# A change to a kernel

A Trainium2 kernel in raw Bass. Each change is traced through the code before it is run; then its result is given, and at the end why.

## The inputs

From the reference program:

~~~python
D_MODEL = 1024
BATCH = 1
SEQ = 1024
DEPTH = 1
DEC_BATCH = 8
DEC_SEQ = 4
PAST_LEN = 8192
PAGE_SIZE = 128
MIX_WIDTH = D_MODEL
POOL_WIDTH = MIX_WIDTH // 2
CONV_WIDTH = MIX_WIDTH - POOL_WIDTH
POOL_WINDOWS = (2, 4, 8, 16)
N_POOL_GROUPS = len(POOL_WINDOWS)
POOL_GROUP = POOL_WIDTH // N_POOL_GROUPS
POOL_STATE = max(POOL_WINDOWS) - 1
CONV_KERNEL = 31
CONV_STATE = CONV_KERNEL - 1
N_IN = POOL_WIDTH + 2 * CONV_WIDTH
PEER_HEADS = 8
PEER_KEY_DIM = 256
PEER_HALF = PEER_KEY_DIM // 2
N_KEYS = 128
N_EXPERTS = N_KEYS * N_KEYS
PEER_TOPK = 16
PEER_BLOCK = 128
N_MOD = 6
EPS = 1e-6
kernel_name = 'hybrid_pool_conformer_peer_adaln_step'
_drawn_inputs = setup_inputs
def setup_inputs(seed: int = 0) -> dict:
    key = jax.random.key(seed)
    ks = jax.random.split(key, 24)
    f32 = jnp.float32
    nrm = lambda k, shp, s: (jax.random.normal(k, shp, f32) * s).astype(f32)
    D = D_MODEL
    return {
        'x_prompt': nrm(ks[0], (BATCH, SEQ, D), 1.0),
        'x_sample': nrm(ks[1], (DEC_BATCH, DEC_SEQ, D), 1.0),
        'state_pool': nrm(ks[2], (DEPTH, DEC_BATCH, POOL_STATE, POOL_WIDTH), 1.0),
        'state_conv': nrm(ks[3], (DEPTH, DEC_BATCH, CONV_STATE, CONV_WIDTH), 0.5),
        'c_prompt': nrm(ks[4], (BATCH, D), 1.0),
        'c_sample': nrm(ks[5], (DEC_BATCH, D), 1.0),
        'w_ada': nrm(ks[6], (DEPTH, D, N_MOD * D), 0.5 * D ** -0.5),
        'b_ada': nrm(ks[7], (DEPTH, N_MOD * D), 0.02),
        'g_norm1': 1.0 + nrm(ks[8], (DEPTH, D), 0.05),
        'g_norm2': 1.0 + nrm(ks[9], (DEPTH, D), 0.05),
        'w_in': nrm(ks[10], (DEPTH, D, N_IN), D ** -0.5),
        'b_in': nrm(ks[11], (DEPTH, N_IN), 0.02),
        'w_pool': nrm(ks[12], (DEPTH, N_POOL_GROUPS, POOL_GROUP, POOL_GROUP), POOL_GROUP ** -0.5),
        'pool_scale': 1.0 + nrm(ks[13], (DEPTH, POOL_WIDTH), 0.1),
        'conv_w': nrm(ks[14], (DEPTH, CONV_KERNEL, 1, CONV_WIDTH), CONV_KERNEL ** -0.5),
        'conv_b': nrm(ks[15], (DEPTH, CONV_WIDTH), 0.02),
        'ln_g': 1.0 + nrm(ks[16], (DEPTH, CONV_WIDTH), 0.05),
        'ln_b': nrm(ks[17], (DEPTH, CONV_WIDTH), 0.02),
        'w_out': nrm(ks[18], (DEPTH, MIX_WIDTH, D), MIX_WIDTH ** -0.5),
        'b_out': nrm(ks[19], (DEPTH, D), 0.02),
        'w_query': nrm(ks[20], (DEPTH, D, PEER_HEADS * PEER_KEY_DIM), D ** -0.5),
        'sub_keys': nrm(ks[21], (DEPTH, PEER_HEADS, 2, N_KEYS, PEER_HALF), PEER_HALF ** -0.5),
        'u_table': nrm(ks[22], (DEPTH, N_EXPERTS, D), D ** -0.5),
        'v_table': nrm(ks[23], (DEPTH, N_EXPERTS, D), PEER_HEADS ** -0.5),
        'g_final': 1.0 + nrm(jax.random.fold_in(key, 99), (D,), 0.05),
    }
def setup_inputs(seed=0):
    import zlib
    import numpy as np
    out = dict(_drawn_inputs(seed))
    spreads = {}
    factors = {'g_norm2': 4.178,
     'b_in': 2.816,
     'pool_scale': 2.735,
     'conv_b': 8.0,
     'ln_g': 6.482,
     'ln_b': 21.447,
     'b_out': 6.887}
    for name, (base, spread) in spreads.items():
        noise = np.random.default_rng([zlib.crc32(name.encode()), seed]).standard_normal(out[name].shape)
        drawn = base * np.exp(spread * noise) if base else spread * noise
        out[name] = __import__('jax').numpy.asarray(drawn.astype(out[name].dtype))
    for name, factor in factors.items():
        out[name] = (out[name] * factor).astype(out[name].dtype)
    return out
~~~

## The kernel

This version passes the check below. Parts that the changes do not touch are left out, as marked.

~~~python
from contextlib import ExitStack
import concourse.bass as bass
from concourse import mybir
F32 = mybir.dt.float32
U32 = mybir.dt.uint32
ALU = mybir.AluOpType
ACT = mybir.ActivationFunctionType
AX = mybir.AxisListType.X
P = 128
D = 1024
KC = D // P
T = 1024
# ... lines 13 to 15 left out
S = NS * TS
# ... lines 17 to 30 left out
NCH = P // CH
# ... lines 32 to 34 left out
PARTS = 4
PK = H * K // PARTS
PIECES = 6
# ... lines 38 to 52 left out
def group_tiles(g):
    out = [("in", g, m, h) for m in range(3) for h in range(2)]
    out += [("out", g, n, i, h) for n in range(len(PASSES[g])) for i in range(2) for h in range(2)]
    return out + [("q", g, q, h) for q in range(PARTS) for h in range(2)]
# ... lines 57 to 74 left out
SCORES += [(part, b) for bs in GROUPS[1:] for part in range(PARTS) for b in bs]
SCORE_NO = {x: i for i, x in enumerate(SCORES)}
TOPS = [(part, b) for b in range(NB + 1) for part in range(PARTS)]
TOP_NO = {x: i for i, x in enumerate(TOPS)}
def query_steps(g):
    out = []
    for part in range(PARTS):
# ... lines 82 to 85 left out
        out.append(("s", part, bs[-1]))
# ... lines 87 to 89 left out
def top_steps(todo):
    out = []
    for i, x in enumerate(todo):
        was = todo[i - 1:i]
        out += [("top", *x, j) for j in range(first_piece(x[1]), 1)] + [("exp", *w) for w in was]
        out += [("top", *x, j) for j in range(max(1, first_piece(x[1])), 3)] + [("nrm", *w) for w in was]
        half = [(w[1], w[0] // 2) for w in was if w[0] % 2 and w != (1, SB)]
        out += [("turn", *h) for h in half] + [("top", *x, 3)] + [("turned", *h) for h in half] + [("top", *x, 4), ("top", *x, 5)]
    b = todo[-1][1]
    return out + [("gap", 1), ("exp", *todo[-1]), ("turn", b, 1), ("gap", 1), ("nrm", *todo[-1]), ("gap", 1), ("turned", b, 1)]
def mixer_steps(g):
# ... lines 101 to 110 left out
    for n, bl in enumerate(PASSES[g]):
# ... lines 112 to 114 left out
        for b in bl:
            if b != SB:
                out += [("gap", 1), ("norm", b)]
        out += [("gap", 2)] + [("turn2", b) for b in bl if b != SB]
        if SB in bl:
            out += [("gap", 3), ("norm", SB), ("gap", 2), ("turn2", SB)]
# ... lines 121 to 123 left out
def lay_out():
    slots = [[] for _ in range((NB + 1) * NCH)]
    load = [0] * len(slots)
    scored = {}
    def cost(i):
        if i[0] in COST_BLOCK:
            return COST_BLOCK[i[0]] * sum(rows(b) for b in GROUPS[i[1]]) / P
        return COST.get(i[0], 0) / (2 if i[0] == "q" and i[2] == SB else 1)
    def fill(items, at, room):
        last = at
        for i in items:
            if i[0] == "gap":
                at = max(at, last + i[1])
                continue
            if i[0] == "s":
                at = max(at, scored.get("last", 0) + 2)
            while load[at] >= (9 if at < LAG else room):
                if LAG <= at < NCH:
                    load[at + 1] += load[at] - room
                at += 1
            slots[at].append(i)
            load[at] += cost(i)
            last = at
            if i[0] == "s":
                scored["last"], scored[i[1:]] = at, at + 1
                for h in range(2):
                    slots[at + h].append(("best", *i[1:], h))
        return at
    def spread(items, s0, s1):
        n = sum(1 for i in items if i[0] == "top")
        at, last = float(s0), s0
        for i in items:
            if i[0] == "gap":
                at = max(at, last + i[1])
                continue
            if i[0] == "top" and i[3] == first_piece(i[2]) and i[1:3] in scored:
                at = max(at, scored[i[1:3]] + 1)
            last = int(at)
            if i[0] == "turn" and (last - V_LAG) % LAG > LAG - 5:
                last = at = last + LAG - (last - V_LAG) % LAG
            slots[last].append(i)
            if i[0] == "top":
                step, left = max(s1 - at, 1) / n, PIECES - 1 - i[3]
                if i[1] == 0 and left:
                    step = min(step, max(NCH * i[2] - 4 - at, 0) / left) if i[2] else step
                at += step
                n -= 1
        return last
    at = 5
    for g in range(1, NG):
        steps = mixer_steps(g) + [("gap", 1)] + query_steps(g)
# ... lines 175 to 181 stand in the diff
        last = spread(top_steps([(part, b) for part in range(PARTS)]), max(last, 24 + 30 * (b - 1)), min(24 + 30 * b, NB * NCH - 3))
    return slots
def build(nc, x_prompt, x_sample, state_pool, state_conv, c_prompt, c_sample, w_ada, b_ada, g_norm1, g_norm2,
          w_in, b_in, w_pool, pool_scale, conv_w, conv_b, ln_g, ln_b, w_out, b_out, w_query, sub_keys,
          u_table, v_table, g_final, y_prompt, y_sample, pool_prompt, conv_prompt, pool_sample, conv_sample):
    x1_dram = nc.dram_tensor("x1_scratch", [NT, D], F32, kind="Internal").ap()
    h2_dram = nc.dram_tensor("h2_scratch", [NB + 1, P, D], F32, kind="Internal").ap()
    mod_dram = nc.dram_tensor("mod_scratch", [12, P, P], F32, kind="Internal").ap()
    with ExitStack() as ctx:
        def sb(name, shape, dt=F32):
            return ctx.enter_context(nc.sbuf_tensor(name, shape, dt))
        def sem(name):
            return ctx.enter_context(nc.semaphore(name))
        ps = [ctx.enter_context(nc.psum_tensor(f"bank{i}", [P, HALF], F32)) for i in range(8)]
        acc = ps[0:2]
        PAIR = ((2, 3), (4, 5))
        PROJ = (4, 5, 2, 3)
        ident = sb("ident", [P, P])
        mean_w = sb("mean_w", [P, P])
        ones1 = sb("ones1", [1, P])
        eps_c = sb("eps_c", [P, 1])
        sel = sb("sel", [P, S])
        iota = sb("iota", [P, K])
        inv = sb("inv", [P, G, 16])
        par = sb("par", [P, 36])
        bi, cb, lg, lb, psc, g1t = (par[:, a:z] for a, z in ((0, 12), (12, 16), (16, 20), (20, 24), (24, 28), (28, 36)))
        cw = sb("cw", [P, CK, G])
        modt = sb("modt", [P, 2, KC, NR])
        keyt = sb("keyt", [P, 2 * H, NKEY])
        wpn = sb("wpn", [P, G, P])
        wpw = sb("wpw", [P, G, P])
        gt1 = sb("gt1", [P, D])
        mod2 = sb("mod2", [P, 4, D])
        S2, A2, GT2 = range(3)
        gfin = mod2[:, 3]
        wring = sb("wring", [P, 2, HK, HALF])
        hbuf = sb("hbuf", [P, KC * MAXN])
        h1t = hbuf[:, :].rearrange("p (k n) -> p k n", k=KC)
        sq, rs = h1t[:, 0:G], h1t[:, G]
        bout = hbuf[0:1, KC * MAXN - D:KC * MAXN]
        mixt = sb("mixt", [P, 2 * G, MAXN])
        h2t = [hbuf[:, i * D:(i + 1) * D].rearrange("p (k t) -> p k t", k=KC) for i in range(3)]
        h2t.append(hbuf[:, 3 * D:3 * D + KC * S].rearrange("p (k t) -> p k t", k=KC))
        st_out = hbuf[0:S, 0:4 * GW].rearrange("p (s n) -> p s n", s=4)
        new_rows = hbuf[:, 4 * GW:4 * GW + 2 * G * S].rearrange("p (a g t) -> p a g t", a=2, g=G)
        BX = PS - 1
        box_a = mixt[:, 0:G, 0:BX + MAXP]
        box_b = hbuf[:, 0:3 * (BX + MAXP)].rearrange("p (g n) -> p g n", g=3)
        BS0, BS1 = 3 * (BX + MAXP), 3 * (BX + MAXP) + G * NS * (BX + TS)
        box_as = hbuf[:, BS0:BS1].rearrange("p (g b n) -> p g b n", g=G, b=NS)
        box_bs = hbuf[:, BS1:BS1 + 3 * NS * (BX + TS)].rearrange("p (g b n) -> p g b n", g=3, b=NS)
        zc = sb("zc", [P, G, CS + MAXP])
# ... lines 234 to 248 left out
        tops = sb("tops", [P, PARTS, 2, 4 * K])
# ... lines 250 to 261 left out
        gate = sb("gate", [P, RING, H, K])
# ... lines 263 to 270 left out
        s_two = dring[:, :, :].rearrange("p (i a) k -> p i a k", i=2)
        act_x = sb("act_x", [P, 2, 4, XW])
        xflat = act_x[:, :, :, :].rearrange("p a j c -> p (a j c)")
        bada = xflat[:, 0:12 * P].rearrange("p (n c) -> p n c", n=12)
        g2q = xflat[:, 12 * P:14 * P].rearrange("p (n c) -> p n c", n=2)
        more = [v_ring[:, 2 * i:2 * i + 2, :].rearrange("p a (b n) -> p (a b) n", n=HALF) for i in range(2)]
        ct = y[:, 0:KC * S].rearrange("p (k r) -> p k r", k=KC)
        modst = y[:, KC * S:KC * S + 2 * P].rearrange("p (n c) -> p n c", n=2)
        more += [r[:, a:a + 2, :].rearrange("p a (b n) -> p (a b) n", n=HALF) for r, a in ((u_ring, 0), (u_ring, 2), (u_ring, 4), (v_ring, 4))]
        more += [s_mem[:, :, :, :].rearrange("p s a m -> p s (a m)")]
        more += [m.rearrange("p a (b n) -> p (a b) n", n=HALF) for m in (h2[:, :, :], mod2[:, GT2:GT2 + 2, :])]
        places = [wring[:, 0], wring[:, 1]] + more
        krow = v_ring[:, 4:6, :].rearrange("p a (b k) -> p (a b) k", k=P)
        s0 = v_ring[:, 4:6, :].rearrange("p a (b c k) -> p (a b) c k", b=2, k=P)
        diag0 = u_ring[:, :, :].rearrange("p a (b k) -> p (a b) k", k=P)
        csil, prow, cwrow = h2[0:NR, 1, :], h2[0:36, 0, 0:P], h2[0:CK * G, 0, P:2 * P]
        sprow, scrow = xr[0:NS * PS, 1, 0:GW], xr[0:NS * CS // 2, 0, :].rearrange("p (h n) -> p h n", h=2)
        def diag_at(g, c, j):
            d = c * CK + j
            if g == 0:
                d %= DIAGS0
                return diag0[:, d] if d < 32 else dring[:, d - 32]
            return dring[:, d % 8]
        NQ = 8
        DIAGS0 = 40
        PE_CONV = 1
        def batch_no(g, c, q):
            return (g * G + c - (G - PE_CONV if g else 0)) * NQ + q
        def batch_freed(g, c, q):
            if g == 0:
                first = c * CK + q * 4
                last = min(first + 4, (c + 1) * CK) - 1
                if last < DIAGS0:
                    return 0
                return (last - DIAGS0) // CK * NQ + (last - DIAGS0) % CK // 4 + 1
            first = c * CK + q * 4
            last = min(first + 4, (c + 1) * CK) - 1
            if last < 8:
                return batch_no(g, 0, 0)
            return batch_no(g, (last - 8) // CK, (last - 8) % CK // 4) + 1
        c_in, par_in, wp_in, key_in, bada_in, g2_in, gfin_in = (
            sem(n) for n in ("c_in", "par_in", "wp_in", "key_in", "bada_in", "g2_in", "gfin_in"))
        w_at = [sem(f"w_at{i}") for i in range(len(places))]
        xr_in = [sem(f"xr_in{i}") for i in range(2)]
        bout0_in, gt1_in, mod2_in = (sem(n) for n in ("bout0_in", "gt1_in", "mod2_in"))
        bout_in, gt1s_in, mod2s_in, gt2_in, h2_in, y_in = (
            sem(n) for n in ("bout_in", "gt1s_in", "mod2s_in", "gt2_in", "h2_in", "y_in"))
        u_in = [sem(f"u_in{i}") for i in range(NU)]
        v_in = [sem(f"v_in{i}") for i in range(NV)]
        mod_stored = [sem(f"mod_stored{i}") for i in range(2)]
        mod_last = sem("mod_last")
        x1_stored = [sem(f"x1_stored{i}") for i in range(2)]
        h2_stored = [sem(f"h2_stored{i}") for i in range(2)]
        st_stored, y_stored = sem("st_stored"), sem("y_stored")
        const_ready, csil_ready, ct_ps, ct_ready, par_ps, par_ready, key_ps, key_ready, wp_ready = (
            sem(n) for n in ("const_ready", "csil_ready", "ct_ps", "ct_ready", "par_ps", "par_ready", "key_ps", "key_ready", "wp_ready"))
        mod_ps, mod_taken, modt_ps, modt_ready = (sem(n) for n in ("mod_ps", "mod_taken", "modt_ps", "modt_ready"))
        bada_zero, x_zero = sem("bada_zero"), sem("x_zero")
        xss, xstd, xn_ready, xt_ps, xt_taken, xs_ready = (
            sem(n) for n in ("xss", "xstd", "xn_ready", "xt_ps", "xt_taken", "xs_ready"))
        proj_ps, sig_ready, glu_done, hp_ready = (sem(n) for n in ("proj_ps", "sig_ready", "glu_done", "hp_ready"))
        diag_ready, diag_used, conv_taken, box_ready, pool_ps, pool_taken, head_ready = (
            sem(n) for n in ("diag_ready", "diag_used", "conv_taken", "box_ready", "pool_ps", "pool_taken", "head_ready"))
        mean_ps, xc_ready, sq_ready, var_ps, lnstd_ready, yn_ready, cm_ready = (
            sem(n) for n in ("mean_ps", "xc_ready", "sq_ready", "var_ps", "lnstd_ready", "yn_ready", "cm_ready"))
        zs_ps, zs_ready, new_ready, st_ps, st_ready = (sem(n) for n in ("zs_ps", "zs_ready", "new_ready", "st_ps", "st_ready"))
        mix_ps, x1_ready, ss_done, std_done, h2_ready, h2_ps, h2t_ready = (
            sem(n) for n in ("mix_ps", "x1_ready", "ss_done", "std_done", "h2_ready", "h2_ps", "h2t_ready"))
        out_used, q_used, q_ps, qt_ready, s_ps, s_taken, s_used, top_ready, exp_ready, found = (
            sem(n) for n in ("out_used", "q_used", "q_ps", "qt_ready", "s_ps", "s_taken", "s_used", "top_ready", "exp_ready", "found"))
        eidt_ps, eidt_ready, fold_ready, s0_used = sem("eidt_ps"), sem("eidt_ready"), sem("fold_ready"), sem("s0_used")
        u_free, v_free, gel_ready, act_ready, act_ps, act_taken, x_ready, acc_free, fin_ss, fin_std, y_ready = (
            sem(n) for n in ("u_free", "v_free", "gel_ready", "act_ready", "act_ps", "act_taken", "x_ready", "acc_free", "fin_ss", "fin_std", "y_ready"))
        steps = lay_out()
        DVE_LAG = 1
        SPREAD_AT = (0, 1)
        turned = [sum(1 for s_ in range(V_LAG + LAG * i) for step in steps[s_] if step[0] == "turn") for i in range(2 * NB)]
        turned.append(2 * NB + 1)
        def halves(s):
            return min(max((s - V_LAG) // LAG + 1, 0), 2 * NB)
        def v_chunk(s):
            return divmod(s - V_LAG, NCH) if 0 <= s - V_LAG < NB * NCH else None
        def s_at(part, b):
            return s_two[:, SCORE_NO[part, b] % 2] if b > 1 else s_mem[:, part] if b else s0[:, part]
        TOP_MEM = {2: 4, 3: 0, 4: 1, 5: 2, 6: 3, 7: 4, SB: 0}
        def best(part, b):
            if b < 2:
                return sv[:, :, :], si[:, :, :]
            q = TOP_MEM[b]
            m = tops[:, part] if q == 4 else s_mem[:, q].rearrange("p a m -> p (a m)").rearrange("p (r v k) -> p r v k", r=PARTS, v=2)[:, part]
            return m[:, 0].rearrange("p (a k) -> p a k", a=4), m[:, 1].bitcast(U32).rearrange("p (a k) -> p a k", a=4)
        def norm_tile(b):
            return h2[:, b] if b < 2 else xr_at("x1", b)[0:rows(b)]
        def cols(b):
            i = GROUPS[GROUP_OF[b]].index(b)
            return i * P, rows(b)
        def h2_cols(b):
            return h2t[3] if b == SB else h2t[GROUPS[GROUP_OF[b]].index(b)]
        def pair(b):
            return PAIR[GROUPS[GROUP_OF[b]].index(b) % 2]
        def q_bank(b):
            return ps[2 + GROUPS[GROUP_OF[b]].index(b)]
        def prompt_cols(g):
            return P * sum(1 for b in GROUPS[g] if b < NB)
        def all_cols(g):
            return sum(rows(b) for b in GROUPS[g])
        def tile_used(i):
            t = TILES[i]
# ... lines 379 to 393 left out
        for s_, todo in enumerate(steps):
            for step in todo:
# ... lines 396 to 398 left out
                elif kind == "x":
                    transfers[s_].append(("xr", XNO["x", step[1]] + 2))
                elif kind == "in" and step[2:] == (2, 1, G - 1):
                    transfers[s_].append(("bout", step[1]))
                elif kind == "add":
                    transfers[s_ + 1].append(("x1", step[1]))
                    if step[1] == LAST:
                        transfers[s_ + 1].append(("gt1",))
                elif kind == "norm":
                    transfers[s_ + 2].append(("h2", step[1]))
                    if step[1] == LAST:
                        transfers[s_ + 2].append(("mod2",))
                elif kind == "turn2" and step[1] < LAST:
                    transfers[s_ + 1].append(("xr", XNO["x1", step[1]] + 2))
                elif kind == "state_out":
                    transfers[s_ + 1].append(("state", step[1]))
        transfers[12].append(("mod",))
# ... lines 416 to 556 left out
                    xr_load(3)
                elif i == TILE_NO["q", 0, 2, 1]:
                    x1_store(0)
                    x1_store(1)
                    xr_load(4)
                    xr_load(5)
            sp.dma_start(pool_sample[0, :, 0:PS - TS, :], state_pool[0, :, TS:PS, :]).then_inc(st_stored, 16)
            sp.dma_start(conv_sample[0, :, 0:CS - TS, :], state_conv[0, :, TS:CS, :]).then_inc(st_stored, 16)
            for s, todo in enumerate(transfers):
                for t in todo:
                    if t[0] == "xr":
                        xr_load(t[1])
                    elif t[0] == "bout":
                        bout_load(t[1])
                    elif t[0] == "x1":
                        x1_store(t[1])
                    elif t[0] == "h2":
                        h2_store(t[1])
                    elif t[0] == "state":
                        state_store(t[1])
                    elif t[0] == "gt1":
                        sample_gt1()
                    elif t[0] == "mod2":
                        sample_mod2()
                    elif t[0] == "mod":
                        last_modulations()
                p = s // NCH
                if s % NCH == NCH - 2 and 0 < p < NB:
                    h2_load(p + 1)
                if s % NCH == V_LAG + 3 and 0 < p < NB:
                    y_store(p - 1)
                    y_load(p)
            y_store(LAST)
            sp.wait_ge(x1_stored[SB % 2], 16 * (SB // 2 + 1))
            for j in range(TS):
                sp.dma_start(y[j * S:j * S + NS, :], x1_dram[T:NT, :].rearrange("(r j) d -> j r d", j=TS)[j]).then_inc(y_in, 16)
                sp.dma_start(mod2[j * S:j * S + NS, GT2].rearrange("p (n j c) -> p n j c", n=2, j=4),
                             mod_dram[10:12].rearrange("n (j q) c -> q n j c", q=S)[1:NR]).then_inc(gt2_in, 16)
            sp.wait_ge(y_ready, NB + 1)
            for j in range(TS):
                sp.dma_start(y_sample[:, j, :], y[j * S:j * S + NS, :]).then_inc(y_stored, 16)
            sp.wait_ge(y_stored, NB * 16 + TS * 16)
            sp.wait_ge(st_stored, 16 * (4 + 2 * NS))
        @block.gpsimd
        def _(pool):
            pool.memset(bada[:, :, :], 0.0)
            pool.memset(g2q[:, :, :], 0.0)
            pool.drain().then_inc(bada_zero, 1)
            pool.memset(ident[:, :], 0.0)
            pool.drain()
            pool.affine_select(out=ident[:, :], in_=ident[:, :], compare_op=ALU.not_equal, fill=1.0, base=0,
                               pattern=[[-1, P]], channel_multiplier=1)
            pool.memset(eps_c[:, :], EPS)
            pool.memset(ones1[:, :], 1.0)
            pool.memset(ct[:, :, :], 0.0)
            pool.memset(mean_w[:, :], 1.0 / GW)
            pool.memset(zp[:, :, 0:PS], 0.0)
            pool.memset(zc[:, :, 0:CS], 0.0)
            pool.memset(sel[:, :], 0.0)
            pool.memset(act_w[:, :], 0.0)
            for g, w in enumerate(WIN):
                for t in range(16):
                    pool.memset(inv[:, g, t:t + 1], w / min(t + 1, w))
            for k in range(K):
                pool.memset(iota[:, k:k + 1], float(k))
            for q in range(4):
                pool.drain()
                pool.affine_select(out=sel[:, :], in_=sel[:, :], compare_op=ALU.not_equal, fill=1.0, base=-q * S,
                                   pattern=[[-1, S]], channel_multiplier=1)
            pool.drain().then_inc(const_ready, 1)
            def first_boxes():
                pool.wait_ge(hp_ready, G)
                a, b, z, n = box_a, box_b, zp, BX + prompt_cols(0)
                pool.tensor_tensor(a[:, :, 0:n], z[:, :, 1:n + 1], z[:, :, 0:n], ALU.add)
                pool.drain()
                pool.tensor_tensor(b[:, :, 2:n], a[:, 1:4, 2:n], a[:, 1:4, 0:n - 2], ALU.add)
                pool.drain()
                pool.tensor_tensor(a[:, 2:4, 6:n], b[:, 1:3, 6:n], b[:, 1:3, 2:n - 4], ALU.add)
                pool.drain()
                pool.tensor_tensor(b[:, 2:3, 14:n], a[:, 3:4, 14:n], a[:, 3:4, 6:n - 8], ALU.add)
                pool.drain()
                for w, k in ((box_a, 0), (box_b, 1)):
                    m = w[:, 0:3:2, BX:BX + 16]
                    last = pool.tensor_tensor(m, m, inv[:, k:k + 3:2, :], ALU.mult)
                last.then_inc(box_ready, 1)
            pool.wait_ge(proj_ps, projected_at(0, 2, G - 1))
            pool.dma_start(bout, b_out).then_inc(bout0_in, 16)
            first_boxes()
            for n in range(4, 10):
                pool.wait_ge(mod_taken, n + 1)
                pool.dma_start(mod_dram[n], modst[:, n % 2]).then_inc(mod_stored[n % 2], 16)
                if n % 2:
                    for i in range(2):
                        pool.wait_ge(mod_stored[i], 16 * (n // 2 - 1))
                    out, ready = {5: (gt1[:, :], gt1_in), 7: (mod2[:, S2], mod2_in), 9: (mod2[:, A2], mod2_in)}[n]
                    mod_row(pool, out, n // 2, 0, P, ready)
            def u_fetch(b, k):
                n = b * P + k
                if k % PK == 0:
                    if b < NB:
                        pool.wait_ge(found, TOP_NO[k // PK, b] + 1)
                    else:
                        pool.wait_ge(fold_ready, 1)
                if n >= NU:
                    pool.wait_ge(u_free, n - NU + 1)
                col = eid[:, b % RING, k:k + 1] if b < NB else eids[:, k:k + 1]
                pool.indirect_dma_start(u_ring[:, n % NU], None, u_table[0], bass.IndirectOffsetOnAxis(ap=col, axis=0)
                                        ).then_inc(u_in[n % NU], 16)
# ... lines 665 to 700 left out
        def _(act):
            act.wait_ge(c_in, 32)
            act.activation(csil, csil, ACT.Silu).then_inc(csil_ready, 1)
            def diagonals(g, c, q):
                if g == NG - 1 and c == 0 and q == 0:
                    act.wait_ge(s_used, PARTS * len(GROUPS[1]))
# ... lines 707 to 784 left out
            def take_scores(part, b):
                act.wait_ge(s_ps, SCORE_NO[part, b] + 1)
                if SCORE_NO[part, b] >= 2 * PARTS + 2:
                    act.wait_ge(s_used, SCORE_NO[part, b] - 2 * PARTS - 1)
# ... lines 789 to 807 left out
            def spread(b, i):
                act.wait_ge(act_taken, 2 * b + i // 2 + 1)
                if b == 0 and i == 0:
                    act.wait_ge(x_zero, 1)
                n = b * P + S * i
                if n >= 2 * S:
                    act.wait_ge(v_free, n - S)
                spots = act_x[:, i % 2, :, XB:XB + 8 * S].rearrange("p j (r c) -> p j r c", c=S)
                if b < NB:
                    src = actt[:, :].rearrange("p (j a q) -> p j a q", j=4, a=2)[:, :, :, 8 * (i % 2):8 * (i % 2) + 8]
                    act.activation(spots[0:HK2, :, :, 0], src[0:HK2, :, 0], ACT.Copy)
                    act.activation(spots[HK2:P, :, :, 16], src[HK2:P, :, 1], ACT.Copy).then_inc(x_ready, 1)
                else:
                    act.activation(spots[HK2:P, :, :, 16], spots[HK2:P, :, :, 17], ACT.Copy)
                    act.activation(spots[:, :, :, 0], actt[:, 0:S].rearrange("p (r j) -> p j r", j=TS), ACT.Copy).then_inc(x_ready, 1)
# ... lines 823 to 872 left out
            for part, b in SCORES[:2 * PARTS]:
# ... lines 874 to 878 left out
            for p in range(NB + 1):
                for c in range(NCH):
                    if v_chunk(p * NCH + c):
# ... lines 882 to 885 left out
                        if i in SPREAD_AT:
                            spread(b, 2 * h + SPREAD_AT.index(i))
                    if p == NB and c == NSG + 2:
                        take_weights(NB, 0)
                        spread(NB, 0)
# ... lines 891 to 896 left out
                    for step in steps[p * NCH + c]:
# ... lines 898 to 926 left out
                        elif kind == "norm":
# ... lines 928 to 938 left out
                        elif kind == "exp":
# ... lines 940 to 944 left out
        def _(dve):
# ... lines 946 to 1002 left out
            def boxes(g):
                dve.wait_ge(hp_ready, g * G + G)
                todo = [(box_a, box_b, zp, BX + prompt_cols(g))]
                if SB in GROUPS[g]:
                    todo.append((box_as, box_bs, zps, BX + TS))
# ... lines 1008 to 1060 left out
            def norm(b):
                n = rows(b)
                x, h = xr_at("x1", b)[0:n], norm_tile(b)
                if b < NB:
                    dve.wait_ge(mod2_in, 16 * 2)
                else:
                    dve.wait_ge(mod2s_in, 16 * NS * 2)
                if b >= 2:
                    dve.wait_ge(x1_stored[b % 2], 16 * (b // 2 + 1))
                dve.wait_ge(std_done, b + 1)
                r = nst[0:n, b % 2, 2:3]
                dve.reciprocal(r, nst[0:n, b % 2, 1:2])
                dve.drain()
                dve.scalar_tensor_tensor(out=h, in0=x, scalar=r, in1=mod2[0:n, A2], op0=ALU.mult, op1=ALU.mult)
                dve.drain()
                dve.tensor_tensor(h, h, mod2[0:n, S2], ALU.add).then_inc(h2_ready, 1)
                dve.drain()
# ... lines 1078 to 1111 left out
            def piece(part, b, i):
# ... lines 1113 to 1120 left out
                elif i == 2:
                    if b < 2:
                        key_top(part, b, 3)
                    if (part, b) == (PARTS - 1, 0):
# ... lines 1125 to 1181 left out
            def weigh(b, h):
                if b < NB:
                    dve.wait_ge(gel_ready, PARTS * b + 2 * h + 2)
# ... lines 1185 to 1189 left out
                else:
                    dve.wait_ge(gel_ready, PARTS * NB + 1)
# ... lines 1192 to 1194 left out
                    for q in range(4):
                        part, where = slice(q * S, (q + 1) * S), slice(q * PK, (q + 1) * PK)
                        dve.tensor_tensor(act_w[part, where], dot[part, b % 2, 0:PK],
                                          gate[part, b % RING, 2 * q:2 * q + 2, :].rearrange("p h k -> p (h k)"), ALU.mult)
                dve.drain().then_inc(act_ready, 1)
            def finish(b):
                dve.wait_ge(v_free, P * (b + 1) if b < NB else P * NB + S)
                dve.wait_ge(gfin_in, 16)
                dve.wait_ge(gt2_in, 16 if b < NB else 16 * (1 + TS))
                for i in range(2):
                    dve.tensor_tensor(scratch[:, i * HALF:(i + 1) * HALF], acc[i][:, :], mod2[:, GT2, i * HALF:(i + 1) * HALF], ALU.mult)
                dve.drain().then_inc(acc_free, 1)
                dve.wait_ge(y_in, 16 * (b + 1 if b < NB else NB + TS))
                dve.tensor_tensor(y[:, :], y[:, :], scratch[:, :], ALU.add)
                dve.drain()
                dve.tensor_tensor_reduce(scratch[:, :], y[:, :], y[:, :], 1.0, 0.0, ALU.mult, ALU.add, st[:, 2:3]).then_inc(fin_ss, 1)
                dve.wait_ge(fin_std, b + 1)
                dve.reciprocal(st[:, 5:6], st[:, 3:4])
                dve.drain()
                dve.scalar_tensor_tensor(out=y[:, :], in0=y[:, :], scalar=st[:, 5:6], in1=gfin, op0=ALU.mult, op1=ALU.mult).then_inc(y_ready, 1)
                dve.drain()
            dve.wait_ge(ct_ps, 1)
            dve.tensor_copy(ct[:, :, 0:NR], ps[7][:, 0:KC * NR].rearrange("p (k r) -> p k r", k=KC)).then_inc(ct_ready, 1)
            dve.wait_ge(bada_in, 16 * 4)
            modulation(0)
            norm_x(0)
            modulation(1)
            dve.wait_ge(par_ps, 1)
            dve.tensor_copy(par[:, :], ps[6][:, 0:36])
            dve.tensor_copy(cw[:, :, :], ps[6][:, P:P + CK * G].rearrange("p (j c) -> p j c", c=G))
            dve.drain().then_inc(par_ready, 1)
            norm_x(1)
            modulation(2)
            modulation(3)
            dve.wait_ge(modt_ps, 4)
            m = ps[6][:, :].rearrange("p (n j q) -> p (n j) q", n=4, q=S)
            dve.tensor_copy(modt[:, 0], m[:, 0:KC, 0:NR])
            dve.scalar_tensor_tensor(out=modt[:, 1], in0=m[:, KC:2 * KC, 0:NR], scalar=1.0, in1=g1t.unsqueeze(2).broadcast_to([P, KC, NR]),
                                     op0=ALU.add, op1=ALU.mult).then_inc(modt_ready, 1)
            for c in range(G):
                glu(0, c)
            dve.drain()
            taps(PE_CONV, G)
            dve.wait_ge(g2_in, 16 * 4)
            for n in (8, 9):
                modulation(n)
            centre(0)
            scale(0)
            add_x(0)
            norm(0)
# ... lines 1245 to 1255 stand in the diff
                        if kind == "state":
                            states()
                        elif kind == "xn":
                            g = GROUP_OF[step[1]]
                            if step[1] == GROUPS[g][0]:
                                halo(g)
                            norm_x(step[1])
                        elif kind == "x" and step[1] == SB:
                            sample_columns()
                        elif kind == "in" and step[2:4] == (1, 1):
                            glu(step[1], step[4])
                        elif kind == "box":
                            boxes(step[1])
                        elif kind == "centre":
                            centre(step[1])
                        elif kind == "var":
                            scale(step[1])
                        elif kind == "add":
                            add_x(step[1])
                        elif kind == "norm":
                            norm(step[1])
                        elif kind == "best":
                            key_tops(*step[1:])
                        elif kind == "top":
                            piece(*step[1:])
                        elif kind == "nrm":
                            normalise(*step[1:])
                        elif kind == "turned":
                            transposed_numbers(*step[1:])
                        elif kind == "state_out" and step[1] == 0:
                            new_states()
                    if p == 0 and c in (8, 9):
                        modulation(2 + c)
                    if p and c == 0:
                        weigh(p - 1, 1)
                    if p < NB and c == LAG:
                        weigh(p, 0)
                    if p and c == V_LAG:
                        finish(p - 1)
                    if p == NB and c == NSG:
                        weigh(NB, 0)
                    if p == LAST and c == NCH - 1:
                        for q in range(4):
                            dve.tensor_copy(eids[q * S:(q + 1) * S, :], eid[q * S:(q + 1) * S, SB % RING, q * PK:(q + 1) * PK])
                        dve.drain().then_inc(fold_ready, 1)
            finish(NB)
        @block.tensor
        def _(pe):
            def tile(*t):
                i = TILE_NO[t]
                pe.wait_ge(w_at[PLACE[i]], 16 * (NTH[i] + 1))
                return places[PLACE[i]]
            def modulation(n):
# ... lines 1309 to 1311 left out
                for h in range(2):
                    w = tile("ada", n, h)
                    for k in range(HK):
                        for j in range(4):
                            last = pe.matmul(bank[j * S:(j + 1) * S, 0:P], ct[:, h * HK + k, :], w[:, k, j * P:(j + 1) * P],
# ... lines 1317 to 1477 left out
            def states_turned():
                xr_wait(pe, "state", 0)
                xr_wait(pe, "state", 1)
                for c in range(G):
                    n = NS * PS
                    pe.transpose(ps[2][:, c * n:(c + 1) * n], sprow[:, c * P:(c + 1) * P], ident[0:n, 0:n])
                    for h in range(2):
                        last = pe.transpose(ps[3 + h][:, c * n:(c + 1) * n], scrow[:, h, c * P:(c + 1) * P], ident[0:n, 0:n])
                last.then_inc(zs_ps, 1)
            def states_out(s):
                g = NG - 1
                if s == 0:
                    pe.wait_ge(new_ready, 1)
                if s >= 2:
                    pe.wait_ge(st_ready, s - 1)
                t = prompt_cols(g)
                for c in range(G):
                    src = (zp[:, c, t:t + PS], zc[:, c, t:t + CS], new_rows[:, 0, c], new_rows[:, 1, c])[s]
                    n = (PS, CS, S, S)[s]
                    last = pe.transpose(ps[2 + s % 2][0:n, c * P:(c + 1) * P], src, ident[:, :])
                last.then_inc(st_ps, 1)
            def weights(b, h):
                i = 2 * b + h
                pe.wait_ge(act_ready, i + 1)
                pe.wait_ge(eidt_ready, turned[i])
                if i:
                    pe.wait_ge(act_taken, i)
                if b < NB:
                    for a in range(2):
                        last = pe.matmul(ps[6][a * HK2:(a + 1) * HK2, P:2 * P], act_w[:, h * HK2:(h + 1) * HK2], ident[:, :], start=True, stop=True)
                    last.then_inc(act_ps, 1)
                else:
                    pe.matmul(ps[6][:, P:P + S], act_w[:, :], sel[:, :], start=True, stop=True).then_inc(act_ps, 1)
            def tokens(b, c):
                i, r = c // 8, c % 8
                if r == 0:
                    pe.wait_ge(x_ready, 4 * b + i + 1)
                if c == 0 and b:
                    pe.wait_ge(acc_free, b)
                n_rows = NCH if b < NB else NSG
                a = XB + 31 * r - 8 * (i % 2)
                for j0 in (0, 2):
                    for j in (j0, j0 + 1):
                        n = b * P + 4 * c + j
                        _, landed, times = v_place(n)
                        pe.wait_ge(landed, 16 * (times + 1))
                    for h in range(2):
                        for j in (j0, j0 + 1):
                            n = b * P + 4 * c + j
                            last = pe.matmul(acc[h][j * S:(j + 1) * S, :], act_x[:, i % 2, j, a:a + S],
                                             v_place(n)[0][:, h * HALF:(h + 1) * HALF], start=(c == 0), stop=(c == n_rows - 1))
                            if h:
                                last.then_inc(v_free, 1)
            pe.wait_ge(const_ready, 1)
            pe.wait_ge(csil_ready, 1)
            for k in range(KC):
                last = pe.transpose(ps[7][:, k * NR:(k + 1) * NR], csil[:, k * P:(k + 1) * P], ident[0:NR, 0:NR])
            last.then_inc(ct_ps, 1)
            pe.wait_ge(ct_ready, 1)
            modulation(0)
            pe.wait_ge(par_in, 16 * 7)
            pe.transpose(ps[6][:, 0:36], prow, ident[0:36, 0:36])
            pe.transpose(ps[6][:, P:P + CK * G], cwrow, ident[0:CK * G, 0:CK * G]).then_inc(par_ps, 1)
            modulation(1)
            modulation(2)
            pe.wait_ge(par_ready, 1)
            modulation_turned(0)
            modulation_turned(1)
            for b in GROUPS[0]:
                x_turned(b)
            modulation(3)
            modulation_turned(2)
            modulation_turned(3)
            for m in range(3):
                for h in range(2):
                    for c in range(G):
                        project(0, m, h, c)
            modulation(4)
            modulation(5)
            for c in range(PE_CONV):
                convolve(0, c, 0, NQ)
            keys_turned(0)
            keys_turned(1)
            for n in range(6, 10):
                modulation(n)
            keys_turned(2)
            keys_turned(3)
            for c in range(G):
                pool_out(0, c)
            mean(0)
            variance(0)
            for b, i in ((0, 0), (0, 1), (1, 0)):
                for h in range(2):
                    mix(b, 0, i, h)
            for part, b in SCORES[:2 * PARTS]:
                if part == 0:
                    h2_turned(b)
                for h in range(2):
                    query(part, b, h)
                scores(part, b)
                if (part, b) == (0, 0):
                    for h in range(2):
                        mix(1, 0, 1, h)
            modulation(10)
            modulation(11)
            for p in range(NB + 1):
                for c in range(NCH):
                    if v_chunk(p * NCH + c):
                        b, vc = v_chunk(p * NCH + c)
                        if vc % LAG == 0:
                            weights(b, vc // LAG)
                        tokens(b, vc)
                    if p == NB and c == NSG + 2:
                        weights(NB, 0)
                    for step in steps[p * NCH + c]:
                        kind = step[0]
                        if kind == "state":
                            states_turned()
                        elif kind == "x":
                            x_turned(step[1])
                        elif kind == "in":
                            project(*step[1:])
# ... lines 1600 to 1625 left out
def kernel(**inputs):
# ... lines 1627 to 1632 left out
    for name in _INS:
        a = _np.ascontiguousarray(inputs[name])
        arrays[f"in_{name}_dram"] = a
        args.append(nc.dram_tensor(f"in_{name}_dram", a.shape, _mybir.dt.from_np(a.dtype), kind="ExternalInput").ap())
    for i, shape in enumerate(_OUTS):
        args.append(nc.dram_tensor(f"out_{i}_dram", shape, _mybir.dt.float32, kind="ExternalOutput").ap())
# ... lines 1639 to 1641 left out
~~~

## The check

Each version is built for the chip and then run in the instruction-level simulator with its race detector on. The run must end, and the outputs must be finite and agree with the reference within bounds. A version can fail by a data race, a semaphore race, a deadlock, NaN or inf, wrong values, a read of memory that it has not written, or a refusal by the build. The simulator fills memory that was never written with NaN and refuses most reads of bytes that still belong to an earlier tile.

## Change 1, to the kernel above

~~~diff
--- before.py
+++ after.py
@@ -175,7 +175,9 @@
         if SB in GROUPS[g]:
             steps += [("state_out", s) for s in range(4)]
         at = fill(steps, at, ROOM[g])
-    spread(top_steps([(part, 0) for part in range(1, PARTS)]), 0, 18)
+    for i in range(PIECES):
+        slots[3 * i // 4].append(("top", 1, 0, i))
+    spread(top_steps([(part, 0) for part in range(1, PARTS)])[PIECES:], 4.5, 20)
     slots[5] += [("exp", 0, 0), ("nrm", 0, 0)]
     last = 0
     for b in range(1, NB + 1):
@@ -1245,11 +1247,12 @@
             for i in range(PIECES):
                 piece(0, 0, i)
             add_x(1)
-            norm(1)
             for p in range(NB + 1):
                 for c in range(NCH):
                     if p < NB or c < NSG:
                         chunk(p, c)
+                    if p == 0 and c == 0:
+                        norm(1)
                     slot = p * NCH + c - DVE_LAG
                     for step in steps[slot] if slot >= 0 else []:
                         kind = step[0]
~~~

### Trace

1. The diff, hunk by hunk.
- Hunk 1: the six pieces `("top", 1, 0, i)` leave the `spread` call and get fixed slots. The rest of block 0's top list is spread from 4.5 to 20 instead of 0 to 18. This touches `slots`, `steps`, `turned`, the DVE, ACT and PE step loops, and `top_ready`, `exp_ready`, `eidt_ready`.
- Hunk 2: `norm(1)` moves from before the DVE loop to just after `chunk(0, 0)`. This touches `h2[:, 1]`, `nst`, `h2_ready`, `std_done`.

2. Is the slice the same items? `todo = [(1,0),(2,0),(3,0)]`. For i = 0, `was = todo[-1:0]` is empty, so there is no exp, nrm or turn. The first entries are `("top",1,0,j)` from `first_piece(0)` to 5. The prologue runs `piece(0, 0, i)` for `range(PIECES)`, which fits `first_piece(0) = 0`; its definition is left out. With 0, `[PIECES:]` drops exactly the six items placed by hand.

3. Fixed slots: `3 * i // 4` gives 0, 0, 1, 2, 3, 3. Before, n = 18 and step 1 gave slots 0 to 5.

4. New spread: n = 12, `at = 4.5`, `last = int(at)`. `scored` is filled only by `fill` for groups g ≥ 1, and block 0 sits in `GROUPS[0]`, so no bump applies. Step is (20 − 4.5)/12 = 1.29.
- top(2,0,0) slot 4; exp(1,0) slot 5; top(2,0,1) slot 5; top(2,0,2) slot 7.
- nrm(1,0) and turn(0,0) land at int(8.375) = 8; before, both were at 9.
- turned(0,0) at 9; top(3,0,0) at int(12.25) = 12; top(3,0,5) at int(18.7) = 18.
- The tail gap gives `at = 20.0`, so exp(3,0) and turn(0,1) sit near 20, or 19 if rounding falls short; before, 18.

All list indices pass through `int`. `last = 4.5` is overwritten by the first item, which is a top, so no float index reaches `slots`.

5. Order of exp and nrm across parts. `slots[5] += [("exp", 0, 0), ("nrm", 0, 0)]` runs after the spread, so these two are appended at the end of slot 5.
- Before: exp(1,0) followed top(2,0,0) at `at = 7`, so slot 7. ACT ran exp(0,0) in slot 5, then exp(1,0).
- After: slot 5 reads fill items, exp(1,0), top(2,0,1), exp(0,0), nrm(0,0). ACT walks `steps[p * NCH + c]` in list order, so it issues exp(1,0) before exp(0,0).

6. Does the swap matter? There is one semaphore, `exp_ready`, for all exps, and the printed waits of this kind count in `TOP_NO` order, as in `pool.wait_ge(found, TOP_NO[k // PK, b] + 1)`. TOP_NO is 0 for (0,0) and 1 for (1,0). The exp and `normalise` bodies are left out. On a counted wait, nrm(0,0) needs `exp_ready ≥ 1`, and after the swap the first increment comes from exp(1,0). DVE then reads part 0's exponentials with no ordering after exp(0,0) writes them. Both increments come from ACT in fixed order, so the wait itself is unambiguous; the unordered pair is the ACT write and the DVE read.

7. Is the read ordered by another route? With `DVE_LAG = 1`, DVE runs slot 5 at c = 6, after `chunk(0, 6)`. exp(0,0) is at the end of ACT's slot 5. An edge exists if `chunk(0, 6)` waits on an ACT compute instruction issued after it; `chunk` is left out. The printed `gel_ready` wait runs from ACT to `weigh`, at c = LAG, which follows DVE's slot steps of that trip. No printed line orders nrm(0,0) after exp(0,0).

8. Deadlock from the swap? exp(1,0) needs top(1,0,4), now in slot 3, which DVE issues at c = 4, ahead of nrm(0,0). No cycle forms there. exp(2,0) at slot 13 follows top(2,0,5) at int(10.96) = 10.

9. Turns. `turned[i]` is recomputed from `steps`, so `weights` waits follow the new slots. turn(0,1) near 20 must precede `V_LAG + LAG`; those constants are left out. The block 1 spread starts at `max(last, 24)` and is unchanged.

10. `norm(1)` after `chunk(0, 0)`. `chunk(0, 0)` needs `u_in[0]`, which needs `found ≥ 1` from `piece(0, 0, ·)` in the prologue. PE's `h2_turned(1)` waits for `h2_ready`. If `SCORES[:8]` has block 0's four parts first, block 0's scores do not depend on `norm(1)`. DVE's slot 0 runs at c = 1, after `norm(1)`. `h2_ready` still increments in the order 0, 1, 2. `norm(1)` ends in `dve.drain()`, and `chunk(0, 0)` reads `h2[:, 0]`, a different row, on the block naming. No fault shows here.

11. Weighing. The certain structural change is exp(1,0) issued ahead of exp(0,0) in slot 5, with nrm(0,0) directly behind. A counted `exp_ready` wait is then met by the wrong part, which leaves an ACT write and a DVE read unordered. Wrong values or NaN would come later than the detector's report. A deadlock through the hidden turn constants is possible but less likely. The forecast is a data race.

Verdict before the run: it fails with a data race (chance of passing: 14 in 100).

### Result

The version failed with a data race.

~~~text
RaceCondition: Single-core race (core 0)
READ(gate) without proper synchronization with prior op WRITE(gate) which is Activation instruction #104, but this READ is only synchronized with Activation instructions through #103.
Prior Instruction I-9185 : ACT Activation wait:S[top_ready]>=1 out=[dt.float32@gate_set:[[384, 128], [1, 32]]] in=[dt.float32@gate_set:[[384, 128], [1, 32]], 0, 1, 0] func=ActivationFunctionType.Exp  update:S[exp_ready]++1
Current Instruction I-10794 : DVE TensorReduce wait:S[exp_ready]>=1 out=[dt.float32@fsum_set:[[2, 128], [1, 2]]] in=[dt.float32@gate_set:[[384, 128], [16, 2], [1, 16]]] op=AluOpType.add axis=AxisListType.X 
~~~

## Trying a fix

Steps 5 to 7 found it: I-9185, Activation #104 with `top_ready>=1`, is exp(0,0); I-10794 is the reduction of nrm(0,0), whose `exp_ready>=1` exp(1,0) meets at #103. Appending slot 5's pair before `spread` runs restores the count's order and keeps the new slots.

~~~diff
--- before.py
+++ after.py
@@ -178,6 +178,6 @@
     for i in range(PIECES):
         slots[3 * i // 4].append(("top", 1, 0, i))
+    slots[5] += [("exp", 0, 0), ("nrm", 0, 0)]
     spread(top_steps([(part, 0) for part in range(1, PARTS)])[PIECES:], 4.5, 20)
-    slots[5] += [("exp", 0, 0), ("nrm", 0, 0)]
     last = 0
     for b in range(1, NB + 1):
~~~

Slot 5 now reads exp(0,0), nrm(0,0), exp(1,0), top(2,0,1) after the fill items, so the first `exp_ready` increment belongs to part 0 and the second to part 1, which nrm(1,0) takes in slot 8. No list grows and no count changes. The remaining risk is a fault the first hid: the later `norm(1)`, or turn(0,1) near slot 20 against the hidden `V_LAG` and `LAG`. Both look ordered by their waits. Chance of passing: 84 in 100.

The patched version passed the check.

The run confirms that issuing exp(0,0) before exp(1,0) clears the race, and it shows no second fault; the patched version was not run on a chip. The patch cures the fault. It keeps every slot of the change and gives up only the swapped issue order inside slot 5. Inserting the pair at the front of slot 5 after `spread` would also restore the order of the exps, but it would move the pair ahead of the fill items too, and it was not run. That #103 is exp(1,0) is likely, since the exp body is left out.

## Why change 1 failed

The rule comes from the message: the exps share one counter, so a wait for a count names a part only while ACT issues the exps in part order. Before the change, the spread from 0 with step 1 protected these lines: it put `exp(1,0)` two slots behind the hand-placed pair, so appending that pair last did no harm.

A chip is exposed too (not run): the Trainium skill, "Trainium Architecture — The Big Picture", states that engines synchronize only through semaphores, so the sum can take values from before the `Exp`, depending on timing.

The trace in hindsight. Step 5 decided it by finding `exp(1,0)` ahead of `exp(0,0)` in slot 5; step 6 drew the race from it.

Step 6 inferred the counted wait from left-out lines, and the message confirms it. Step 7 left `chunk` open; the message shows that no other edge covers the read. The slots in step 4 from `turn(0,0)` on assume that the `V_LAG`/`LAG` bump does not fire, and those constants are left out. Steps 2, 8, 9 and 10 also rested on left-out lines. The patched version keeps the fixed tops, the 4.5 to 20 spread and the moved `norm(1)` and passes, which settles the doubts about a failure there for the simulator.

To carry over. When a schedule change moves steps between slots and one counting semaphore serves them all, recompute each slot and the append order inside it, hand-placed items included, and check that the producer engine still increments in the order that the waits count, or that another wait orders each reader after the step it reads.
